# A change to a kernel

A Trainium2 kernel in Tile. Each change is traced through the code before it is run; then its result is given, and at the end why.

## The inputs

From the reference program:

~~~python
D_MODEL = 2048
BATCH = 1
SEQ = 512
DEPTH = 2
HEAD_DIM = 128
RET_HEADS = 6
RET_W = RET_HEADS * HEAD_DIM
RET_CHUNK = 128
DIFF_HEADS = 4
DIFF_QK = HEAD_DIM // 2
DIFF_W = DIFF_HEADS * HEAD_DIM
Q_BLOCK = 128
LRU_W = 768
LRU_BLOCKS = 8
LRU_BW = LRU_W // LRU_BLOCKS
CONV_W = 4
LRU_C = 8.0
D_MIX = RET_W + DIFF_W + LRU_W
SPLIT_SIZES = (RET_W, RET_W, RET_W, RET_W,
               DIFF_W, DIFF_W, DIFF_W, DIFF_W,
               LRU_W, LRU_W)
D_IN = sum(SPLIT_SIZES)
ROPE_THETA = 10000.0
EPS = 1e-6
kernel_name = "hybrid_retention_diffattn_rglru_block"
_drawn_inputs = setup_inputs
def setup_inputs(seed: int = 0) -> dict:
    key = jax.random.key(seed)
    ks = jax.random.split(key, 20)
    f32 = jnp.float32
    x = jax.random.normal(ks[0], (BATCH, SEQ, D_MODEL), f32)
    positions = jnp.broadcast_to(jnp.arange(SEQ, dtype=jnp.int32), (BATCH, SEQ))
    pre_norm_g = 1.0 + 0.05 * jax.random.normal(ks[1], (DEPTH, D_MODEL), f32)
    w_in = jax.random.normal(ks[2], (DEPTH, D_MODEL, D_IN), f32) * (D_MODEL ** -0.5)
    diff_lambda_q1 = 0.1 * jax.random.normal(ks[3], (DEPTH, DIFF_QK), f32)
    diff_lambda_k1 = 0.1 * jax.random.normal(ks[4], (DEPTH, DIFF_QK), f32)
    diff_lambda_q2 = 0.1 * jax.random.normal(ks[5], (DEPTH, DIFF_QK), f32)
    diff_lambda_k2 = 0.1 * jax.random.normal(ks[6], (DEPTH, DIFF_QK), f32)
    diff_subln_g = 1.0 + 0.05 * jax.random.normal(ks[7], (DEPTH, HEAD_DIM), f32)
    lru_conv_w = jax.random.normal(ks[8], (DEPTH, CONV_W, LRU_W), f32) * (CONV_W ** -0.5)
    lru_conv_b = 0.01 * jax.random.normal(ks[9], (DEPTH, LRU_W), f32)
    lru_wa = jax.random.normal(ks[10], (DEPTH, LRU_BLOCKS, LRU_BW, LRU_BW), f32) * (LRU_BW ** -0.5)
    lru_ba = 0.01 * jax.random.normal(ks[11], (DEPTH, LRU_W), f32)
    lru_wx = jax.random.normal(ks[12], (DEPTH, LRU_BLOCKS, LRU_BW, LRU_BW), f32) * (LRU_BW ** -0.5)
    lru_bx = 0.01 * jax.random.normal(ks[13], (DEPTH, LRU_W), f32)
    u = jax.random.uniform(ks[14], (DEPTH, LRU_W), f32, minval=0.9, maxval=0.999)
    s = u ** (1.0 / LRU_C)
    lru_lambda = jnp.log(s) - jnp.log1p(-s)
    w_out = jax.random.normal(ks[15], (DEPTH, D_MIX, D_MODEL), f32) * (D_MIX ** -0.5)
    post_norm_g = 1.0 + 0.05 * jax.random.normal(ks[16], (DEPTH, D_MODEL), f32)
    return {"x": x, "positions": positions, "pre_norm_g": pre_norm_g, "w_in": w_in,
            "diff_lambda_q1": diff_lambda_q1, "diff_lambda_k1": diff_lambda_k1,
            "diff_lambda_q2": diff_lambda_q2, "diff_lambda_k2": diff_lambda_k2,
            "diff_subln_g": diff_subln_g, "lru_conv_w": lru_conv_w, "lru_conv_b": lru_conv_b,
            "lru_wa": lru_wa, "lru_ba": lru_ba, "lru_wx": lru_wx, "lru_bx": lru_bx,
            "lru_lambda": lru_lambda, "w_out": w_out, "post_norm_g": post_norm_g}
def setup_inputs(seed=0):
    import zlib
    import numpy as np
    out = dict(_drawn_inputs(seed))
    spreads = {}
    factors = {'lru_ba': 49.682, 'lru_bx': 29.224}
    for name, (base, spread) in spreads.items():
        noise = np.random.default_rng([zlib.crc32(name.encode()), seed]).standard_normal(out[name].shape)
        drawn = base * np.exp(spread * noise) if base else spread * noise
        out[name] = __import__('jax').numpy.asarray(drawn.astype(out[name].dtype))
    for name, factor in factors.items():
        out[name] = (out[name] * factor).astype(out[name].dtype)
    return out
~~~

## The kernel

This version passes the check below. Parts that the changes do not touch are left out, as marked.

~~~python
import math
from collections import deque
from itertools import chain
from contextlib import ExitStack
from fractions import Fraction
import numpy as np
import concourse.bass as bass
import concourse.tile as tile
from concourse import mybir
from concourse._compat import with_exitstack
F32 = mybir.dt.float32
F32R = mybir.dt.float32r
# ... lines 13 to 16 left out
AX = mybir.AxisListType
PSUM = bass.MemoryType.PSUM
DRAM = bass.MemoryType.DRAM
P = 128
DM = 2048
S = 512
DEPTH = 2
NK = DM // P
NT = S // P
D_MIX = 2048
RET_H = 6
DIFF_H = 4
LRU_W = 768
# ... lines 30 to 44 stand in the diff
_INV_RET = [
    1065353216, 1063071321, 1061099790, 1059396409, 1057924709, 1056341746, 1054144565, 1052246229,
    1050606087, 1049189025, 1047353397, 1045237791, 1043409929, 1041830679, 1040466226, 1038387316,
# ... lines 48 to 60 left out
def _pieces(scale, bits, count):
    rest = Fraction(62831853071795864769252867665590057683943387987502, 10 ** 49) * scale
    unit = Fraction(2) ** int(rest).bit_length()
    out = []
    for _ in range(count):
        unit /= 2 ** bits
        q = rest // unit * unit
        rest -= q
# ... lines 69 to 77 stand in the diff
    V, A, G, T = nc.vector, nc.scalar, nc.gpsimd, nc.tensor
    ctx.enter_context(tc.manual_schedule(engines={mybir.EngineType.SP}))
    const = ctx.enter_context(tc.tile_pool(name="const", bufs=1))
    up = ctx.enter_context(tc.tile_pool(name="up", bufs=NU))
    wp = ctx.enter_context(tc.tile_pool(name="wp", bufs=WBUFS))
    tp = ctx.enter_context(tc.tile_pool(name="tp", bufs=8))
    pb = ctx.enter_context(tc.tile_pool(name="pb", bufs=4, space=PSUM))
    pm = ctx.enter_context(tc.tile_pool(name="pm", bufs=3, space=PSUM))
    pa = ctx.enter_context(tc.tile_pool(name="pa", bufs=1, space=PSUM))
    dp = ctx.enter_context(tc.tile_pool(name="dp", bufs=1, space=DRAM))
    uid = [0]
    def nm(s):
        uid[0] += 1
        return f"{s}_{uid[0]}"
    def U(s, dt=F32):
        return up.tile([P, S], dt, tag="u", name=nm(s))
    def tiny(s, n):
        t = tp.tile([P, 32], F32, tag="tiny", name=nm(s))
        return t[:, :n]
    def SM(s):
        return pm.tile([P, S], F32, tag="sm", name=nm(s))
# ... lines 99 to 104 stand in the diff
    mret = cmt[:, CM_RET:CM_RET + P]
    pp = []
    for l in range(DEPTH):
        pp.append(const.tile([P, PP_N], F32, name=f"pp{l}"))
    nc.scalar.dma_start(pp[0], ppar[0])
    mhalf = const.tile([P, 8], F32, name="mhalf")
    G.memset(mhalf, -0.5)
# ... lines 112 to 139 stand in the diff
        for _ in range(n):
            for g in list(side)[:1]:
                try:
                    next(g)
                except StopIteration:
                    side.remove(g)
# ... lines 146 to 192 stand in the diff
    sin_d = const.tile([P, S], F32, name="sin_d")
    magic = 12582912.0
    def tables():
        pi_ = U("posi", I32)
        nc.sync.dma_start(pi_, pos.rearrange("b s -> (b s)").partition_broadcast(P))
        nc.sync.dma_start(cpt, cp)
        nc.sync.dma_start(pp[1], ppar[1])
# ... lines 200 to 255 left out
    ssy = const.tile([P, NT, 4], F32, name="ssy")
    msy = const.tile([P, NT], F32, name="msy")
    rstd = const.tile([P, NT], F32, name="rstd")
    junk = const.tile([P, S], F32, name="junk")
    lamneg = const.tile([P, DEPTH], F32, name="lamneg")
    lruc = const.tile([P, DEPTH, LRU_T], F32, name="lruc")
    subg = const.tile([P, DEPTH], F32, name="subg")
# ... lines 263 to 266 left out
    def layer_params(l):
        lam_init = 0.8 - 0.6 * math.exp(-0.3 * l)
        lq = U("lq")
        nc.sync.dma_start(lq[:, :256], lamqk[l].partition_broadcast(P))
        d = tiny("dots", 2)
        for j in range(2):
            V.tensor_tensor(lq[:, 256 + 64 * j:320 + 64 * j], lq[:, 128 * j:128 * j + 64],
                            lq[:, 128 * j + 64:128 * j + 128], op=ALU.mult)
            V.tensor_reduce(d[:, j:j + 1], lq[:, 256 + 64 * j:320 + 64 * j], op=ALU.add, axis=AX.X)
        yield
        two = tiny("two", 8)
        V.memset(two, 2.0)
        log2e = 1.4426950408889634
        V.tensor_scalar(d, d, log2e, None, op0=ALU.mult)
        e = tiny("e", 2)
        G.tensor_tensor(e, two[:, :2], d, op=ALU.pow)
        yield
        V.tensor_tensor(lamneg[:, l:l + 1], e[:, 1:2], e[:, 0:1], op=ALU.subtract)
        V.tensor_scalar(lamneg[:, l:l + 1], lamneg[:, l:l + 1], -lam_init, None, op0=ALU.add)
        V.tensor_scalar(subg[:, l:l + 1], pp[l][:, PP_SUB:PP_SUB + 1], 1.0 - lam_init, None, op0=ALU.mult)
        lam = pp[l][:, PP_LAM:PP_LAM + LRU_T]
        na = tiny("na", LRU_T)
        V.tensor_scalar(na, lam, -1.0, None, op0=ALU.mult)
        V.tensor_tensor(na, na, lam, op=ALU.min)
        V.tensor_scalar(na, na, log2e, None, op0=ALU.mult)
        u = tiny("u", LRU_T)
        G.tensor_tensor(u, two[:, :LRU_T], na, op=ALU.pow)
        yield
        den = tiny("den", LRU_T)
        V.tensor_scalar(den, u, 2.0, None, op0=ALU.add)
        V.reciprocal(den, den)
        V.tensor_tensor(u, u, den, op=ALU.mult)
        s2 = tiny("s2", LRU_T)
        V.tensor_tensor(s2, u, u, op=ALU.mult)
        acc = tiny("acc", LRU_T)
        V.tensor_scalar(acc, s2, 1.0 / 19, 1.0 / 17, op0=ALU.mult, op1=ALU.add)
        for n in (15, 13, 11, 9, 7, 5, 3, 1):
            V.tensor_tensor(acc, acc, s2, op=ALU.mult)
            V.tensor_scalar(acc, acc, 1.0 / n, None, op0=ALU.add)
        V.tensor_tensor(acc, acc, u, op=ALU.mult)
        mn = tiny("mn", LRU_T)
        V.tensor_scalar(mn, lam, 0.0, None, op0=ALU.min)
        V.scalar_tensor_tensor(acc, acc, -2.0, mn, op0=ALU.mult, op1=ALU.add)
        V.tensor_scalar(lruc[:, l, :], acc, 8.0, None, op0=ALU.mult)
        yield
    def layer_rstd(st):
        ss = tiny("ss", NT)
        V.tensor_reduce(ss, ssx, op=ALU.add, axis=AX.X)
        rsqrt_mean(rstd, ss, DM, NT)
        yield
        ps = SM("rsb")
        for tb in range(NT):
# ... lines 319 to 325 left out
    def lead(n):
        for _ in range(n):
            yield
    def ready():
        prepared[0] = True
        yield
# ... lines 332 to 334 left out
    def rope(st, raw, dst, key, kind):
        yield from wait_ready()
# ... lines 337 to 345 left out
        (G if kind == 'ret' else V).tensor_tensor(raw, raw, t2, op=ALU.add)
# ... lines 347 to 351 left out
    def stack(st, nat, h, kind):
        lo_, hi_ = slice(0, 64), slice(64, 128)
# ... lines 354 to 372 left out
    def evac_rope(st, ps, dst, key, kind):
        raw = U("qk")
        V.tensor_tensor(raw, ps, st["rsb"], op=ALU.mult)
        side.append(rope(st, raw, dst, key, kind))
    def diff_attention(l, st):
        dv = st["dv"]
        st["dod"] = {}
        units = [(i, h) for i in range(NT) for h in range(DIFF_H)]
        s0s, s1s, wts, accs, pws = {}, {}, {}, {}, {}
        def stage_a(i, h):
# ... lines 383 to 401 left out
            for c, sums in ((0, s0s[i]), (1, s1s[i])):
                p = U("pr")
                A.activation(p[:, :n], sc[c][:, :n], AF.Exp, bias=mx[:, c:c + 1], scale=0.125,
                             accum_out=sums[:, h:h + 1])
# ... lines 406 to 411 left out
        def stage_b(i, h):
# ... lines 413 to 417 left out
            wt = U("wT")
            A.copy(wt[:, :n], ps[:, :n])
            wts[i, h] = wt
        def stage_c(i, h):
            if h == 0:
                accs[i] = pa.tile([P, S], F32, tag="acc", name=nm("acc"))
            wt = wts.pop((i, h))
# ... lines 425 to 427 left out
            if h == DIFF_H - 1:
# ... lines 429 to 432 left out
                ss = tiny("dss", 4)
# ... lines 434 to 444 left out
        for n in range(len(units) + 2):
            if n < len(units):
                stage_a(*units[n])
            if 0 <= n - 1 < len(units):
                stage_b(*units[n - 1])
            if 0 <= n - 2 < len(units):
                stage_c(*units[n - 2])
# ... lines 452 to 463 stand in the diff
        return s
    def evac_dg(st):
        def f(tb, ps):
            s = silu_gate(ps, tb, S, "dgs")
            V.scalar_tensor_tensor(s, ps, rstd[:, tb:tb + 1], s, op0=ALU.mult, op1=ALU.mult)
            st["dg"][tb] = s
        return f
    def diff_final(l, st):
        for tb in range(NT):
            V.tensor_tensor(st["dod"][tb], st["dod"][tb], st["dg"][tb], op=ALU.mult)
        yield
        for h in range(DIFF_H):
# ... lines 476 to 485 stand in the diff
        wts = []
        for g in range(2):
            raw, hi, lo = U("gwr"), U("gwh", F32R), U("gwl", F32R)
            nw = 4 * BW
            nc.sync.dma_start(raw[:BW, :nw], gw[l, hf, g])
            A.copy(hi[:BW, :nw], raw[:BW, :nw])
            V.tensor_tensor(lo[:BW, :nw], raw[:BW, :nw], hi[:BW, :nw], op=ALU.subtract)
            wts.append((hi, lo))
# ... lines 494 to 496 left out
        for j in range(3):
            t = 3 * hf + j
            lx = st["lx"][t]
# ... lines 500 to 508 left out
            lo = U("xl", F32R)
# ... lines 510 to 515 left out
        for g in range(2):
            wh, wl = wts[g]
            for b in range(4):
                ps = SM("gate")
                cols = slice(b * BW, (b + 1) * BW)
# ... lines 521 to 554 left out
    def evac_lx(st, ps, t):
        o = U("lx")
        V.tensor_tensor(o, ps, st["rsb"], op=ALU.mult)
        st["lx"][t] = o
    def evac_lg(st, ps, t):
        o = U("lg")
        V.tensor_tensor(o, ps, st["rsb"], op=ALU.mult)
        s = U("lgs")
# ... lines 563 to 579 stand in the diff
                     start=True, stop=True)
        pk = SM("rk")
        for n in range(NT - 1):
            T.transpose(pk[:, n * P:(n + 1) * P], k[:, n * P:(n + 1) * P], ident)
        sT = U("sT")
        V.scalar_tensor_tensor(sT.rearrange("p (n i) -> p n i", n=NT), ps.rearrange("p (n i) -> p n i", n=NT),
                               cpt[:, CP_KW + h:CP_KW + h + 1], mret[:, None, :].to_broadcast([P, NT, P]),
                               op0=ALU.mult, op1=ALU.mult)
        kn = U("kn")
        A.activation(kn[:, :384], pk[:, :384], AF.Identity, scale=cpt[:, CP_KD + h:CP_KD + h + 1])
# ... lines 590 to 609 left out
        A.activation(sq, po, AF.Square)
        ss = tiny("rss", 4)
        V.tensor_reduce(ss, sq.rearrange("p (n e) -> p n e", n=NT), op=ALU.add, axis=AX.X)
        V.tensor_scalar(ss, ss, cpt[:, CP_G2 + h:CP_G2 + h + 1], EPS, op0=ALU.mult, op1=ALU.add)
        f = tiny("rf", 4)
        G.tensor_tensor(f, ss, mhalf[:, :4], op=ALU.pow)
        V.tensor_scalar(f, f, cpt[:, CP_G1 + h:CP_G1 + h + 1], None, op0=ALU.mult)
        o = U("ro")
# ... lines 618 to 664 stand in the diff
                st["xr"][tb, n] = t
                if n % 2:
                    yield
    def squares(st, tbs):
        for t in tbs:
            for q in range(4):
# ... lines 671 to 700 stand in the diff
        rs, y, xr = st["ry"][tb], st["y"][tb, n], st["xr"].pop((tb, n))
        if last and n == 3:
            A.activation(y, y, AF.Identity, scale=rs)
            G.tensor_tensor(y, y, xr, op=ALU.add)
        else:
            V.scalar_tensor_tensor(y, y, rs, xr, op0=ALU.mult, op1=ALU.add)
# ... lines 707 to 746 stand in the diff
                i = base + b
                if i < 6:
                    evac_lx(st, ps, i)
                else:
# ... lines 751 to 784 stand in the diff
        xts[k] = U("xT")
        nc.sync.dma_start(xts[k], xt[k * P:(k + 1) * P, :])
    def start_h(k):
        hi, lo = U("hhi", F32R), U("hlo", F32R)
        g = pp[0][:, PP_G + k:PP_G + k + 1]
# ... lines 790 to 795 stand in the diff
        for k in range(NK):
            j = int(k % NPOOL == 1)
            sq = U("xsq")
            A.activation(sq, xts[k], AF.Square)
            if j in acc:
                (V, G)[j].tensor_tensor(acc[j], acc[j], sq, op=ALU.add)
            else:
                acc[j] = sq
            if k % 2:
                yield
        ps = SM("ssx")
        for tb in range(NT):
            for j in range(2):
                T.matmul(ps[:, tb:tb + 1], lhsT=acc[j][:, tb * P:(tb + 1) * P], rhs=ones,
                         start=(j == 0), stop=(j == 1))
        V.tensor_copy(ssx[:, :, 0], ps[:, :NT])
        V.memset(ssx[:, :, 1:], 0.0)
        yield from layer_rstd(st)
# ... lines 814 to 816 left out
    for n in range(NWARM):
        T.matmul(wps, lhsT=warm[:, :P], rhs=warm, start=(n == 0), stop=(n == NWARM - 1))
    V.tensor_copy(junk[:, :1], wps[:, :1])
    for k in range(NK):
        if k % 2 == 0 and k // 2 in XLEAD:
            ensure(XLEAD[k // 2])
        if k > 1:
            load_xt(k)
        start_h(k)
# ... lines 826 to 844 stand in the diff
    f32 = np.float32
    idx = np.arange(P, dtype=np.float64)
    lg = np.log1p(-np.power(2.0, -5.0 - np.arange(RET_H)))
    cp = np.zeros((P, CP_N), f32)
    cp[:64, CP_INV] = np.array(_INV_RET, np.uint32).view(f32)
    cp[64:96, CP_INV] = np.array(_INV_DIFF, np.uint32).view(f32)
    cp[96:128, CP_INV] = np.array(_INV_DIFF, np.uint32).view(f32)
    cp[:, CP_SGN] = np.where(np.arange(P) >= 96, -1.0, 1.0)
# ... lines 853 to 863 left out
def _lru_order():
    order = []
    for hf in range(2):
# ... lines 867 to 870 left out
def _param_block(inp, lru):
    f32 = np.float32
    pp = np.zeros((DEPTH, P, PP_N), f32)
# ... lines 874 to 876 left out
    for col, name in ((PP_CB, "lru_conv_b"), (PP_BA, "lru_ba"), (PP_BX, "lru_bx"), (PP_LAM, "lru_lambda")):
        v = np.asarray(inp[name])[:, lru]
        pp[:, :, col:col + LRU_T] = v.reshape(DEPTH, LRU_T, P).transpose(0, 2, 1)
    pp[:, :, PP_SUB] = np.asarray(inp["diff_subln_g"])
    for g, name in enumerate(("lru_ba", "lru_bx")):
        for hf in range(2):
            pp[:, :BW, PP_SB + 2 * g + hf] = np.asarray(inp[name])[:, (4 * hf + 3) * BW:(4 * hf + 4) * BW]
    return pp
def _gate_blocks(inp):
# ... lines 886 to 891 stand in the diff
    return w.transpose(0, 4, 1, 3, 2, 5).reshape(d, c // S, r // (2 * P), P, 2 * S)
def kernel(**inputs):
    import concourse.bacc as _bacc
    from concourse.bass_utils import run_bass_kernel_spmd as _run
    cp, cm = _constants()
# ... lines 897 to 904 stand in the diff
        "in_xt": x[0].T,
        "in_pos": np.asarray(inputs["positions"]),
        "in_ppar": _param_block(inputs, lru),
        "in_lamqk": lam,
        "in_w_in": _chunks(w_in[:, :, cols]),
        "in_gw": _gate_blocks(inputs),
        "in_w_out": _chunks(w_out[:, rows, :]),
        "in_postg": np.asarray(inputs["post_norm_g"]),
# ... lines 913 to 917 left out
    args = [nc.dram_tensor(k, v.shape, mybir.dt.from_np(v.dtype), kind="ExternalInput").ap()
            for k, v in arrays.items()]
    args.append(nc.dram_tensor("out_0", (1, S, DM), F32, kind="ExternalOutput").ap())
# ... lines 921 to 924 left out
~~~

## The check

Each version is built for the chip and then run in the instruction-level simulator with its race detector on. The run must end, and the outputs must be finite and agree with the reference within bounds. A version can fail by a data race, a semaphore race, a deadlock, NaN or inf, wrong values, a read of memory that it has not written, or a refusal by the build. The simulator fills memory that was never written with NaN and refuses most reads of bytes that still belong to an earlier tile. Tile gives a tile its slot at its first write; tiles of one tag take their slots in the order in which the code first writes them, while other ready work may be reordered; a deadlock over slots is found when the kernel is built. The race detector takes semaphore waits and drains, with what follows from them, as order. Queue order serves between TensorE's matmuls and transposes, except in the row-tile case below; on another engine it does not order a compute instruction's write after an earlier compute instruction's read, whatever the distance. It also counts as data races, when nothing orders them, two engines on one PSUM bank and 32-partition quadrant, reads included; two matmuls from different row tiles of one tiling mode into one bank and quadrant; and two Pool instructions in which different Q7 cores both read or both write the same 16 partitions, the cores being counted from each operand's start partition. A wait on an engine's compute instruction covers its earlier compute instructions. Most reads of SBUF or PSUM bytes last written under another tensor's name are refused, padding included.

## Change 1, to the kernel above

~~~diff
--- before.py
+++ after.py
@@ -30,15 +30,16 @@
 LRU_T = LRU_W // P
 BW = 96
 EPS = 1e-6
-NU = 77
+NU = 75
 WBUFS = 3
+RBUFS = 4
 NWARM = 9
 NPOOL = 4
 LEAD, SLEAD, RLEAD = 4, 8, 6
-DEFER = 3
 HP = 300
 XLEAD = {0: 0, 1: 1, 2: 2, 4: 3, 5: 4, 6: 5}
-C_RQ, C_RV, C_RG, C_DQ, C_DK, C_DV, C_DG, C_LX = 0, 1536, 2304, 3072, 3584, 4096, 4608, 5120
+(G_DV, G_V, G_G, G_VG, G_DQ, G_DK, G_LX, G_LX1, G_LX2, G_R0, G_R1, G_R2, G_DG) = range(13)
+K_LRU, K_RET, K_DIFF = (0, 1, 8, 9, 2, 3), (10, 11, 4, 5, 12, 13), (6, 7, 14, 15)
 PP_G, PP_CW, PP_CB, PP_BA, PP_BX, PP_LAM, PP_SUB, PP_SB, PP_N = 0, 16, 40, 46, 52, 58, 64, 65, 69
 CP_INV, CP_SGN, CP_KW, CP_KD, CP_G1, CP_G2, CP_N = 0, 1, 2, 8, 14, 20, 26
 CM_ID, CM_RET, CM_DIFF, CM_N = 0, 128, 256, 768
@@ -69,9 +70,17 @@
         out.append(float(q))
     return out
 class Pass:
-    def __init__(self, form, wsrc, kts, banks, act, evac, defer=False):
-        self.form, self.wsrc, self.kts = form, wsrc, kts
-        self.banks, self.act, self.evac, self.defer = banks, act, evac, defer
+    def __init__(self, form, wsrc, act, evac):
+        self.form, self.wsrc, self.act, self.evac = form, wsrc, act, evac
+class Pair:
+    def __init__(self, w1, w2, act, sums, out1, out2):
+        self.w, self.act, self.sums, self.out = (w1, w2), act, sums, (out1, out2)
+        self.x, self.b22 = {}, {}
+A11_B11, A12_B21, S1_T1, S2_T2, S4_B22, S3_T3, A22_T4 = range(7)
+SUM_OF = {S1_T1: 0, S2_T2: 1, S4_B22: 3, S3_T3: 2}
+UNITS = ([(A11_B11, c) for c in range(4)] + [(A12_B21, c) for c in range(4)] + [(S1_T1, c) for c in range(4)]
+         + [(s, c) for c in range(4) for s in (S2_T2, S4_B22)]
+         + [(S3_T3, c) for c in range(4)] + [(A22_T4, c) for c in range(4)])
 @with_exitstack
 def tile_hybrid_trunk(ctx, tc, x, xt, pos, ppar, lamqk, w_in, gw, w_out, postg, cp, cm, out):
     nc = tc.nc
@@ -99,6 +108,9 @@
     x2 = x.rearrange("b s d -> (b s) d")
     out2 = out.rearrange("b s d -> (b s) d")
     xs = dp.tile([S, DM], F32, name="xs")
+    sums_in = [dp.tile([4, 4, 2, P, S], F32, name=f"sums_in{l}") for l in range(DEPTH)]
+    sums_out = [dp.tile([4, 4, 2, P, S], F32, name=f"sums_out{l}") for l in range(DEPTH)]
+    vg = [dp.tile([S, 3 * S], F32, name=f"vg{l}") for l in range(DEPTH)]
     cmt = const.tile([P, CM_N], F32, name="cmt")
     cpt = const.tile([P, CP_N], F32, name="cpt")
     ident = cmt[:, CM_ID:CM_ID + P]
@@ -112,28 +124,73 @@
     ones = const.tile([P, 1], F32, name="ones")
     G.memset(ones, 1.0)
     A.activation(ones, ones, AF.Identity)
-    passes = []
-    chunk_list = []
-    chunk_tiles = {}
+    units = []
+    unit_tiles = {}
     loaded = [0]
     last_copy = [None]
-    def load_chunk(i):
-        p, c = chunk_list[i]
-        raw = wp.tile([P, 2, S], F32, tag="raw", name=nm("raw"))
-        hi = wp.tile([P, 2, S], F32R, tag="whi", name=nm("whi"))
-        lo = wp.tile([P, 2, S], F32R, tag="wlo", name=nm("wlo"))
-        src = p.wsrc[c].rearrange("p (k c) -> p k c", k=2)
-        for a, b in (((0, 1), (1, 2)) if i == 0 else ((0, 2),)):
-            if i == 0:
-                load_xt(a)
-            nc.sync.dma_start(raw[:, a:b, :], src[:, a:b, :])
-            last_copy[0] = A.copy(hi[:, a:b, :], raw[:, a:b, :])
-            V.tensor_tensor(lo[:, a:b, :], raw[:, a:b, :], hi[:, a:b, :], op=ALU.subtract)
-        chunk_tiles[i] = (hi, lo)
+    def load_raw(src):
+        raw = wp.tile([P, 2, S], F32, tag="raw", name=nm("raw"), bufs=RBUFS)
+        nc.sync.dma_start(raw, src.rearrange("p (k c) -> p k c", k=2))
+        return raw
+    def split_tiles():
+        return (wp.tile([P, 2, S], F32R, tag="whi", name=nm("whi")),
+                wp.tile([P, 2, S], F32R, tag="wlo", name=nm("wlo")))
+    def split(hi, lo, raw):
+        last_copy[0] = A.copy(hi, raw)
+        V.tensor_tensor(lo, raw, hi, op=ALU.subtract)
+    def load_first(p):
+        src = p.wsrc[0].rearrange("p (k c) -> p k c", k=2)
+        raw = wp.tile([P, 2, S], F32, tag="raw", name=nm("raw"), bufs=RBUFS)
+        hi, lo = split_tiles()
+        for a in range(2):
+            load_xt(a)
+            nc.sync.dma_start(raw[:, a:a + 1, :], src[:, a:a + 1, :])
+            split(hi[:, a:a + 1, :], lo[:, a:a + 1, :], raw[:, a:a + 1, :])
+        return hi, lo
+    def load_pair_unit(p, s, c):
+        w1, w2 = p.w
+        sums = None
+        if s in SUM_OF:
+            sums = U("sh", F32R), U("sl", F32R)
+            assert (SUM_OF[s], c) in p.sums.written
+            for part in range(2):
+                nc.sync.dma_start(sums[part].bitcast(F32), p.sums.dram[SUM_OF[s], c, part])
+        hi, lo = split_tiles()
+        if s in (A11_B11, S1_T1, S2_T2, A22_T4):
+            if s == A11_B11:
+                p.x[c] = [U("wx"), U("wx")]
+                for kk in range(2):
+                    nc.sync.dma_start(p.x[c][kk], w1[c][:, kk * S:(kk + 1) * S])
+            else:
+                raw = load_raw(w2[c] if s == S1_T1 else w2[c + 4] if s == S2_T2 else w1[c + 4])
+                if s == S2_T2:
+                    p.b22[c] = raw
+                for kk in range(2):
+                    G.tensor_tensor(p.x[c][kk], p.x[c][kk], raw[:, kk, :], op=ALU.add)
+            for kk in range(2):
+                split(hi[:, kk, :], lo[:, kk, :], p.x[c][kk])
+            if s == A22_T4:
+                del p.x[c]
+        elif s == S3_T3:
+            raw, more = load_raw(w2[c]), load_raw(w2[c + 4])
+            G.tensor_tensor(raw, raw, more, op=ALU.add)
+            split(hi, lo, raw)
+        else:
+            split(hi, lo, p.b22.pop(c) if s == S4_B22 else load_raw(w1[c + 4]))
+        return hi, lo, sums
     def ensure(i):
-        while loaded[0] <= min(i, len(chunk_list) - 1):
+        while loaded[0] <= min(i, len(units) - 1):
+            n = loaded[0]
+            p, u = units[n]
             with tc.high_priority(HP):
-                load_chunk(loaded[0])
+                if isinstance(p, Pair):
+                    unit_tiles[n] = load_pair_unit(p, *u)
+                elif n == 0:
+                    unit_tiles[n] = load_first(p)
+                else:
+                    hi, lo = split_tiles()
+                    split(hi, lo, load_raw(p.wsrc[u]))
+                    unit_tiles[n] = hi, lo
             loaded[0] += 1
     side = deque()
     def pump(n=1):
@@ -146,47 +203,135 @@
     def drain():
         while side:
             pump()
-    cbase = [0]
+    ubase = [0]
     def run_pass(p):
-        nb = len(p.banks)
-        ps = {b: pb.tile([P, S], F32, tag="big", name=nm("big")) for b in p.banks}
-        nch = len(p.kts) // 2
-        base = cbase[0]
-        cbase[0] += nch
-        cnt = {b: 0 for b in p.banks}
-        total = len(p.kts) * 3
+        ps = {b: pb.tile([P, S], F32, tag="big", name=nm("big")) for b in range(4)}
+        base = ubase[0]
+        ubase[0] += 8
         def mm(c, b):
-            hi, lo = chunk_tiles[base + c]
+            hi, lo = unit_tiles[base + c]
             for kk in range(2):
-                ah, al = p.act[p.kts[2 * c + kk]]
-                for wt, at in ((hi, ah), (hi, al), (lo, ah)):
+                ah, al = p.act[2 * c + kk]
+                for n, (wt, at) in enumerate(((hi, ah), (hi, al), (lo, ah))):
                     if p.form == "A":
                         lhsT, rhs = wt[:, kk, b * P:(b + 1) * P], at
                     else:
                         lhsT, rhs = at[:, b * P:(b + 1) * P], wt[:, kk, :]
-                    T.matmul(ps[b], lhsT=lhsT, rhs=rhs, start=(cnt[b] == 0), stop=(cnt[b] == total - 1))
-                    cnt[b] += 1
-            if cnt[b] == total:
+                    T.matmul(ps[b], lhsT=lhsT, rhs=rhs, start=(c == kk == n == 0), stop=(c == 7 and kk == 1 and n == 2))
+            if c == 7:
                 with tc.high_priority(HP):
                     p.evac(b, ps[b])
-        order = []
-        rest = 0
-        if p.defer:
-            order += [(c, b) for c in range(DEFER) for b in p.banks[:2]]
-            order += [(c, b) for b in p.banks[2:] for c in range(DEFER)]
-            rest = DEFER
-        tail = nch - (2 if nb == 4 else 3)
-        for c in range(rest, tail):
-            order += [(c, b) for b in p.banks]
-        for b in p.banks:
-            order += [(c, b) for c in range(tail, nch)]
+        order = [(c, b) for c in range(6) for b in range(4)]
+        order += [(c, b) for b in range(4) for c in (6, 7)]
         for n, (c, b) in enumerate(order):
-            ensure(base + max(c, n // nb) + 2)
+            ensure(base + max(c, n // 4) + 2)
             mm(c, b)
             if n % 2 == 1:
                 pump()
-        for c in range(nch):
-            del chunk_tiles[base + c]
+        for c in range(8):
+            del unit_tiles[base + c]
+    def run_pair(p, begin=()):
+        base = ubase[0]
+        ubase[0] += len(UNITS)
+        ps, c1, c5 = {}, {}, {}
+        lo_, hi_ = slice(0, 256), slice(256, 512)
+        def stationary(s, c, kk, part, sums):
+            if s in SUM_OF:
+                return sums[part][:, kk * 256:(kk + 1) * 256]
+            k = 2 * c + kk + (0 if s == A11_B11 else 8)
+            return p.act[k][part][:, hi_ if s == A22_T4 else lo_]
+        def evac(s, t, x):
+            o1, o2 = p.out
+            if s == A11_B11:
+                c1[t] = U("c1")
+                A.copy(c1[t], x)
+            elif s == A12_B21:
+                e = U("e")
+                V.tensor_tensor(e, x, c1[t], op=ALU.add)
+                o1(t, e)
+            elif s == S1_T1:
+                c5[t] = U("c5")
+                A.copy(c5[t], x)
+            elif s == S2_T2:
+                V.tensor_tensor(c1[t], x, c1[t], op=ALU.subtract)
+                V.tensor_tensor(c5[t], c5[t], c1[t], op=ALU.add)
+            elif s == S4_B22:
+                e = U("e")
+                V.tensor_tensor(e, x, c5[t], op=ALU.add)
+                o2(t, e)
+            elif s == S3_T3:
+                V.tensor_tensor(c5[t], c5[t], x, op=ALU.subtract)
+                V.tensor_tensor(c1[t], x, c1[t], op=ALU.subtract)
+                o2(2 + t, c5.pop(t))
+            else:
+                V.tensor_tensor(c1[t], x, c1[t], op=ALU.add)
+                o1(2 + t, c1.pop(t))
+        for n, (s, c) in enumerate(UNITS):
+            if (s, c) in begin:
+                side.append(begin[s, c]())
+            ensure(base + n + 3)
+            hi, lo, sums = unit_tiles.pop(base + n)
+            for t in range(2):
+                if c == 0:
+                    ps[s, t] = pb.tile([P, S], F32, tag="big", name=nm("big"))
+                for kk in range(2):
+                    ah, al = (stationary(s, c, kk, part, sums)[:, t * P:(t + 1) * P] for part in range(2))
+                    for m, (wt, at) in enumerate(((hi, ah), (hi, al), (lo, ah))):
+                        T.matmul(ps[s, t], lhsT=at, rhs=wt[:, kk, :], start=(c == kk == m == 0),
+                                 stop=(c == 3 and kk == 1 and m == 2))
+                if c == 3:
+                    with tc.high_priority(HP):
+                        evac(s, t, ps.pop((s, t)))
+            pump(2)
+    class Sums:
+        def __init__(self, dram, f):
+            self.dram, self.f, self.made, self.written = dram, f, {}, set()
+        def make(self, c, n, eng):
+            f, made = self.f, self.made
+            t = made[c, n] = U("sf")
+            def minus(dst, a, b):
+                if isinstance(a, tuple):
+                    eng.tensor_tensor(dst, a[0], b, op=ALU.subtract)
+                    eng.tensor_tensor(dst, dst, a[1], op=ALU.add)
+                else:
+                    eng.tensor_tensor(dst, a, b, op=ALU.subtract)
+            for kk in range(2):
+                cols = slice(kk * 256, (kk + 1) * 256)
+                (a11, a21), (a12, a22) = f[2 * c + kk], f[2 * c + kk + 8]
+                if n == 0:
+                    minus(t[:, cols], a21, a22)
+                elif n == 1:
+                    minus(t[:, cols], a11, made[c, 0][:, cols])
+                elif n == 2:
+                    minus(t[:, cols], a11, a21)
+                else:
+                    minus(t[:, cols], a12, made[c, 1][:, cols])
+            hi, lo = U("sfh", F32R), U("sfl", F32R)
+            A.copy(hi, t)
+            eng.tensor_tensor(lo, t, hi, op=ALU.subtract)
+            for part, x in enumerate((hi, lo)):
+                nc.gpsimd.dma_start(self.dram[n, c, part], x.bitcast(F32))
+            self.written.add((n, c))
+            if n == 3:
+                del made[c, 0], made[c, 1], made[c, 3]
+            if n == 2:
+                del made[c, 2]
+                for k in (2 * c, 2 * c + 1, 2 * c + 8, 2 * c + 9):
+                    del f[k]
+        def rest(self, eng):
+            for c in range(4):
+                for n in (1, 3):
+                    self.make(c, n, eng)
+                    yield
+            for c in range(4):
+                self.make(c, 2, eng)
+                yield
+        def chunk(self, c, eng):
+            for n in (0, 1, 3, 2):
+                self.make(c, n, eng)
+                yield
+    def halves(x):
+        return x[:, :256], x[:, 256:]
     cos_r = const.tile([P, S], F32, name="cos_r")
     sin_r = const.tile([P, S], F32, name="sin_r")
     cos_d = const.tile([P, S], F32, name="cos_d")
@@ -452,12 +597,34 @@
             yield
             if units[min(n, 15)][0] >= 2:
                 yield
-    def evac_dv(st):
-        def f(tb, ps):
-            t = U("dv")
-            A.activation(t, ps, AF.Identity, scale=rstd[:, tb:tb + 1])
-            st["dv"][tb] = t
+    def out_dv(st):
+        def f(tb, e):
+            def task():
+                A.activation(e, e, AF.Identity, scale=rstd[:, tb:tb + 1])
+                st["dv"][tb] = e
+                yield
+            side.append(task())
         return f
+    def out_vg(l, block, gate0):
+        def f(tb, e):
+            def task():
+                r = rstd[:, tb:tb + 1]
+                if gate0:
+                    V.tensor_scalar(e[:, :gate0], e[:, :gate0], r, None, op0=ALU.mult)
+                if gate0 < S:
+                    s = U("rgs")
+                    A.activation(s[:, gate0:], e[:, gate0:], AF.Sigmoid, scale=r)
+                    V.scalar_tensor_tensor(e[:, gate0:], e[:, gate0:], r, s[:, gate0:], op0=ALU.mult, op1=ALU.mult)
+                nc.gpsimd.dma_start(vg[l][tb * P:(tb + 1) * P, block * S:(block + 1) * S], e)
+                yield
+            side.append(task())
+        return f
+    def load_vg(l, h, gate):
+        t = U("rvg")
+        col = (gate * S + h * P) if h < 4 else 2 * S + gate * 256 + (h - 4) * P
+        nc.sync.dma_start(t.rearrange("p (n e) -> p n e", n=NT),
+                          vg[l].rearrange("(n p) c -> p n c", p=P)[:, :, col:col + P])
+        return t
     def silu_gate(ps, tb, width, name):
         s = U(name)
         A.activation(s[:, :width], ps, AF.Sigmoid, scale=rstd[:, tb:tb + 1])
@@ -476,10 +643,9 @@
             ps = SM("dT")
             for tb in range(NT):
                 T.transpose(ps[:, tb * P:(tb + 1) * P], st["dod"][tb][:, h * P:(h + 1) * P], ident)
-            hi, lo = U("mhi", F32R), U("mlo", F32R)
-            A.activation(hi, ps, AF.Identity, scale=subg[:, l:l + 1])
-            V.scalar_tensor_tensor(lo, ps, subg[:, l:l + 1], hi, op0=ALU.mult, op1=ALU.subtract)
-            st["mix"][6 + h] = (hi, lo)
+            m = U("mf")
+            A.activation(m, ps, AF.Identity, scale=subg[:, l:l + 1])
+            mixed(l, st, K_DIFF[h], m)
             yield
     def lru_half(l, st, hf):
         pr = pp[l]
@@ -563,17 +729,16 @@
         A.activation(s, o, AF.Sigmoid)
         G.tensor_tensor(s, s, o, op=ALU.mult)
         st["lg"][t] = s
-    def lru_final(st):
+    def lru_final(l, st):
         for t in range(LRU_T):
             m = st["lh"][t]
             V.tensor_tensor(m, m, st["lg"][t], op=ALU.mult)
-            hi, lo = U("mhi", F32R), U("mlo", F32R)
-            A.copy(hi, m)
-            V.tensor_tensor(lo, m, hi, op=ALU.subtract)
-            st["mix"][10 + t] = (hi, lo)
+            mixed(l, st, K_LRU[t], m)
             yield
     def ret_head(l, st, h):
-        q, k, v = st["rq"][h], st["rk"][h], st["rv"][h]
+        v = load_vg(l, h, 0)
+        yield
+        q, k = st["rq"][h], st["rk"][h]
         ps = SM("rs")
         for n in range(NT):
             T.matmul(ps[:, n * P:(n + 1) * P], lhsT=k[:, n * P:(n + 1) * P], rhs=q[:, n * P:(n + 1) * P],
@@ -618,47 +783,36 @@
         V.tensor_tensor(o.rearrange("p (n e) -> p n e", n=NT), po.rearrange("p (n e) -> p n e", n=NT),
                         f[:, :, None].to_broadcast([P, NT, P]), op=ALU.mult)
         st["ro"][h] = o
-        del st["rq"][h], st["rk"][h], st["rv"][h]
+        del st["rq"][h], st["rk"][h]
         yield
     def ret_all(l, st, heads):
         for h in heads:
             yield from ret_head(l, st, h)
-    def ret_final(st, heads):
+    def ret_final(l, st, heads):
         for h in heads:
+            g = load_vg(l, h, 1)
+            yield
             o = st["ro"].pop(h)
-            G.tensor_tensor(o, o, st["rg"][h], op=ALU.mult)
+            G.tensor_tensor(o, o, g, op=ALU.mult)
             ps = SM("rT")
             for tb in range(NT):
                 T.transpose(ps[:, tb * P:(tb + 1) * P], o[:, tb * P:(tb + 1) * P], ident)
-            hi, lo = U("mhi", F32R), U("mlo", F32R)
-            A.copy(hi, ps)
-            V.tensor_tensor(lo, ps, hi, op=ALU.subtract)
-            st["mix"][h] = (hi, lo)
+            m = U("mf")
+            A.copy(m, ps)
+            mixed(l, st, K_RET[h], m)
             yield
-    def evac_rvg(st, items):
-        def f(tb, ps):
-            gl = [j for j, (kind, h) in enumerate(items) if kind == "g"]
-            if gl:
-                g0, g1 = gl[0] * P, (gl[-1] + 1) * P
-                s = silu_gate(ps[:, g0:g1], tb, g1 - g0, "rgs")
-            for j, (kind, h) in enumerate(items):
-                d = st["rv" if kind == "v" else "rg"]
-                if h not in d:
-                    d[h] = U("r" + kind)
-                dst = d[h][:, tb * P:(tb + 1) * P]
-                src = ps[:, j * P:(j + 1) * P]
-                if kind == "v":
-                    if j % 2:
-                        A.activation(dst, src, AF.Identity, scale=rstd[:, tb:tb + 1])
-                    else:
-                        V.tensor_scalar(dst, src, rstd[:, tb:tb + 1], None, op0=ALU.mult)
-                else:
-                    V.scalar_tensor_tensor(dst, src, rstd[:, tb:tb + 1], s[:, j * P - g0:(j + 1) * P - g0],
-                                           op0=ALU.mult, op1=ALU.mult)
-        return f
-    def load_x(l, st):
+    def mixed(l, st, k, m):
+        hi, lo = U("mhi", F32R), U("mlo", F32R)
+        A.copy(hi, m)
+        V.tensor_tensor(lo, m, hi, op=ALU.subtract)
+        st["mix"][k] = (hi, lo)
+        st["mf"][k] = halves(m)
+        c = k % 8 // 2
+        if all(n in st["mf"] for n in (2 * c, 2 * c + 1, 2 * c + 8, 2 * c + 9)):
+            side.appendleft(st["sums_out"].chunk(c, G))
+    def load_x(l, st, half):
         src = x2 if l == 0 else xs
-        for tb in range(NT):
+        for tb in (2 * half, 2 * half + 1):
             for n in range(4):
                 t = U("xr")
                 nc.sync.dma_start(t, src[tb * P:(tb + 1) * P, n * S:(n + 1) * S])
@@ -671,30 +825,36 @@
                 A.activation(junk, st["y"][t, q], AF.Square, accum_out=ssx[:, t, q:q + 1])
                 if q % 2:
                     yield
-    def evac_y(l, st, n):
-        def f(tb, ps):
-            y = U("y")
-            A.activation(junk, ps, AF.Square, accum_out=ssy[:, tb, n:n + 1])
+    def out_y(l, st, n):
+        def f(tb, y):
+            A.activation(junk, y, AF.Square, accum_out=ssy[:, tb, n:n + 1])
             st["y"][tb, n] = y
-            if n == 3:
+            here = [m for m in range(4) if (tb, m) in st["y"]]
+            if len(here) == 4:
                 ms = tiny("sy", 1)
-                V.scalar_tensor_tensor(ms, ssy[:, tb, 3:4], 1.0 / DM, msy[:, tb:tb + 1], op0=ALU.mult, op1=ALU.add)
+                V.scalar_tensor_tensor(ms, ssy[:, tb, n:n + 1], 1.0 / DM, msy[:, tb:tb + 1], op0=ALU.mult, op1=ALU.add)
                 st["ry"][tb] = tiny("ry", 1)
                 G.tensor_tensor(st["ry"][tb], ms, mhalf[:, :1], op=ALU.pow)
-            V.tensor_tensor(y, ps, st["pg"][n], op=ALU.mult)
-            if n == 2:
+            V.tensor_tensor(y, y, st["pg"][n], op=ALU.mult)
+            if len(here) == 3:
                 ss = tiny("sy", 1)
-                V.tensor_reduce(ss, ssy[:, tb, :3], op=ALU.add, axis=AX.X)
+                V.tensor_tensor(ss, ssy[:, tb, 0:1], ssy[:, tb, 1:2], op=ALU.add)
+                V.tensor_tensor(ss, ss, ssy[:, tb, n:n + 1], op=ALU.add)
                 V.tensor_scalar(msy[:, tb:tb + 1], ss, 1.0 / DM, EPS, op0=ALU.mult, op1=ALU.add)
-            if n == 3 and l == DEPTH - 1:
+            if len(here) == 4 and l == DEPTH - 1:
                 for q in range(4):
                     finish(l, st, tb, q)
-            elif n == 3:
-                if tb % 2:
-                    for q in range(4):
-                        for t in (tb - 1, tb):
-                            finish(l, st, t, q)
-                    side.append(squares(st, (tb - 1, tb)))
+            elif len(here) == 4 and tb % 2:
+                for q in (0, 2, 1, 3):
+                    for t in (tb - 1, tb):
+                        finish(l, st, t, q)
+                    turn(l, st, tb // 2, q)
+                if tb == 3:
+                    nx = st["next"]["sums_in"]
+                    for c in range(4):
+                        nx.make(c, 0, V)
+                    side.append(nx.rest(G))
+                side.append(squares(st, (tb - 1, tb)))
         return f
     def finish(l, st, tb, n):
         last = l == DEPTH - 1
@@ -707,40 +867,48 @@
         dst = out2 if last else xs
         eng = nc.sync if last and tb >= 2 else nc.gpsimd
         eng.dma_start(dst[tb * P:(tb + 1) * P, n * S:(n + 1) * S], y)
-        if not last:
-            hn = st["next"]["h"]
+    def turn(l, st, half, n):
+        hn, fn = st["next"]["h"], st["next"]["f"]
+        cols = slice(half * 256, half * 256 + 256)
+        for jj in range(2):
             ps = SM("hT")
-            for j in range(4):
-                T.transpose(ps[:, j * P:(j + 1) * P], y[:, j * P:(j + 1) * P], ident)
-            for j in range(4):
-                k = 4 * n + j
+            for j in range(2):
+                for i in range(2):
+                    y = st["y"][2 * half + i, n]
+                    T.transpose(ps[:, j * 256 + i * P:j * 256 + (i + 1) * P],
+                                y[:, (2 * jj + j) * P:(2 * jj + j + 1) * P], ident)
+            fb = U("hf") if half else None
+            for j in range(2):
+                k = 4 * n + 2 * jj + j
                 if k not in hn:
                     hn[k] = (U("hhi", F32R), U("hlo", F32R))
-                hi, lo = (t[:, tb * P:(tb + 1) * P] for t in hn[k])
+                hi, lo = (t[:, cols] for t in hn[k])
                 g = pp[l + 1][:, PP_G + k:PP_G + k + 1]
-                A.activation(hi, ps[:, j * P:(j + 1) * P], AF.Identity, scale=g)
-                V.scalar_tensor_tensor(lo, ps[:, j * P:(j + 1) * P], g, hi, op0=ALU.mult, op1=ALU.subtract)
+                src = ps[:, j * 256:(j + 1) * 256]
+                if half:
+                    f = fb[:, j * 256:(j + 1) * 256]
+                    A.activation(f, src, AF.Identity, scale=g)
+                    fn[k] = (tuple(t[:, :256].bitcast(F32) for t in hn[k]), f)
+                A.activation(hi, src, AF.Identity, scale=g)
+                V.scalar_tensor_tensor(lo, src, g, hi, op0=ALU.mult, op1=ALU.subtract)
     def new_state():
         return {k: {} for k in ("h", "dq", "dk", "dqs", "dks", "dv", "dg", "lx", "lg", "lh", "rq", "rk", "rv", "rg", "ro",
-                                "mix", "y", "ry", "xr", "pg")}
+                                "mix", "y", "ry", "xr", "pg", "f", "mf")}
     states = [new_state() for _ in range(DEPTH)]
+    for l in range(DEPTH):
+        states[l]["sums_in"] = Sums(sums_in[l], states[l]["f"])
+        states[l]["sums_out"] = Sums(sums_out[l], states[l]["mf"])
     for l in range(DEPTH - 1):
         states[l]["next"] = states[l + 1]
-    allk = list(range(NK))
-    outk = list(range(10, 16)) + list(range(0, 10))
     layer_passes = []
     for l in range(DEPTH):
         st = states[l]
         W = w_in[l]
-        tbs = list(range(NT))
-        def A_(c0, evac):
-            return Pass("A", W[c0 // S], allk, tbs, st["h"], evac)
-        def B_(c0, evac, defer=False):
-            return Pass("B", W[c0 // S], allk, tbs, st["h"], evac, defer)
-        def ev_rq(st, base):
+        def A_(g, evac):
+            return Pass("A", W[g], st["h"], evac)
+        def ev_r(st, p):
             def f(b, ps):
-                i = base + b
-                evac_rope(st, ps, st["rq"] if i < 6 else st["rk"], i % 6, "ret")
+                evac_rope(st, ps, st["rk"] if b % 2 else st["rq"], 2 * p + b // 2, "ret")
             return f
         def ev_l(st, base):
             def f(b, ps):
@@ -751,34 +919,30 @@
                     evac_lg(st, ps, i - 6)
             return f
         seq = [
-            (B_(C_DV, evac_dv(st), l > 0), []),
-            (A_(C_DQ, lambda b, ps, st=st: evac_rope(st, ps, st["dq"], b, "dq")), []),
-            (A_(C_DK, lambda b, ps, st=st: evac_rope(st, ps, st["dk"], b, "dk")),
+            (A_(G_DQ, lambda b, ps, st=st: evac_rope(st, ps, st["dq"], b, "dq")), []),
+            (Pair(W[G_DV], W[G_V], st["h"], st["sums_in"], out_dv(st), out_vg(l, 0, S)), []),
+            (Pair(W[G_G], W[G_VG], st["h"], st["sums_in"], out_vg(l, 1, 0), out_vg(l, 2, 256)), []),
+            (A_(G_DK, lambda b, ps, st=st: evac_rope(st, ps, st["dk"], b, "dk")),
              [lambda st=st, l=l: diff_attention(l, st)]),
-            (A_(C_LX, ev_l(st, 0)), [lambda st=st, l=l: lru_half(l, st, 0)]),
-            (A_(C_LX + 512, ev_l(st, 4)), [lambda st=st, l=l: lru_half(l, st, 1)]),
-            (A_(C_LX + 1024, ev_l(st, 8)), [lambda st=st: lru_final(st)]),
-            (A_(C_RQ, ev_rq(st, 0)), []),
-            (A_(C_RQ + 512, ev_rq(st, 4)), []),
-            (A_(C_RQ + 1024, ev_rq(st, 8)), []),
-            (B_(C_RV, evac_rvg(st, [("v", 0), ("v", 1), ("v", 2), ("v", 3)])),
-             [lambda st=st, l=l: ret_all(l, st, range(4))]),
-            (B_(C_RV + 512, evac_rvg(st, [("v", 4), ("v", 5), ("g", 0), ("g", 1)])),
-             [lambda st=st, l=l: ret_all(l, st, (4, 5))]),
-            (B_(C_RV + 1024, evac_rvg(st, [("g", 2), ("g", 3), ("g", 4), ("g", 5)])),
-             [lambda st=st: ret_final(st, range(6))]),
-            (B_(C_DG, evac_dg(st)), [lambda st=st, l=l: diff_final(l, st)]),
+            (A_(G_LX, ev_l(st, 0)), [lambda st=st, l=l: lru_half(l, st, 0)]),
+            (A_(G_LX1, ev_l(st, 4)), [lambda st=st, l=l: lru_half(l, st, 1)]),
+            (A_(G_LX2, ev_l(st, 8)), [lambda st=st, l=l: lru_final(l, st)]),
+            (A_(G_R0, ev_r(st, 0)), [lambda st=st, l=l: ret_all(l, st, (0, 1))]),
+            (A_(G_R1, ev_r(st, 1)), [lambda st=st, l=l: ret_all(l, st, (2, 3)),
+                                     lambda st=st, l=l: ret_final(l, st, (0, 1))]),
+            (A_(G_R2, ev_r(st, 2)), [lambda st=st, l=l: ret_all(l, st, (4, 5)),
+                                     lambda st=st, l=l: ret_final(l, st, range(2, 6))]),
+            (Pass("B", W[G_DG], st["h"], evac_dg(st)), [lambda st=st, l=l: diff_final(l, st)]),
         ]
+        if l:
+            seq[0:3] = seq[1:3] + seq[0:1]
         WO = w_out[l]
-        for n in range(4):
-            groups = [tbs] if n < 3 else [[0, 1], [2, 3]]
-            for g in groups:
-                seq.append((Pass("B", WO[n], outk, g, st["mix"], evac_y(l, st, n)), []))
+        for n in (0, 2):
+            seq.append((Pair(WO[n], WO[n + 1], st["mix"], st["sums_out"], out_y(l, st, n), out_y(l, st, n + 1)), []))
         layer_passes.append(seq)
         for p, _ in seq:
-            passes.append(p)
-            for c in range(len(p.kts) // 2):
-                chunk_list.append((p, c))
+            for u in (UNITS if isinstance(p, Pair) else range(8)):
+                units.append((p, u))
     st = states[0]
     xts = {}
     def load_xt(k):
@@ -790,6 +954,14 @@
         A.activation(hi, xts[k], AF.Identity, scale=g)
         V.scalar_tensor_tensor(lo, xts[k], g, hi, op0=ALU.mult, op1=ALU.subtract)
         st["h"][k] = (hi, lo)
+    def start_sums():
+        for c in range(4):
+            for k in (2 * c, 2 * c + 1, 2 * c + 8, 2 * c + 9):
+                G.tensor_scalar(xts[k], xts[k], pp[0][:, PP_G + k:PP_G + k + 1], None, op0=ALU.mult)
+                st["f"][k] = halves(xts.pop(k))
+            st["sums_in"].make(c, 0, G)
+            yield
+        yield from st["sums_in"].rest(G)
     def start_norm():
         nc.sync.dma_start(cmt, cm)
         acc = {}
@@ -826,19 +998,19 @@
     for l in range(DEPTH):
         st = states[l]
         if l == 0:
-            side.append(chain(start_norm(), lead(LEAD), tables(), layer_params(0), layer_params(1), ready()))
+            side.append(chain(start_norm(), start_sums(), tables(), layer_params(0), layer_params(1), ready()))
         else:
             side.append(chain(lead(RLEAD), layer_rstd(st)))
         for i, (p, tasks) in enumerate(layer_passes[l]):
-            if i == 13:
+            if i >= 11:
                 drain()
-            if i in (13, 14, 15, 16):
-                n = i - 13
-                st["pg"][n] = U("pg")
-                nc.sync.dma_start(st["pg"][n], postg[l, n * S:(n + 1) * S].partition_broadcast(P))
-            if i == 15:
-                side.append(load_x(l, st))
-            run_pass(p)
+                for n in (2 * i - 22, 2 * i - 21):
+                    st["pg"][n] = U("pg")
+                    nc.sync.dma_start(st["pg"][n], postg[l, n * S:(n + 1) * S].partition_broadcast(P))
+            if i == 12:
+                run_pair(p, {(A12_B21, 0): lambda st=st, l=l: load_x(l, st, 0), (A22_T4, 1): lambda st=st, l=l: load_x(l, st, 1)})
+            else:
+                (run_pair if isinstance(p, Pair) else run_pass)(p)
             for t in tasks:
                 side.append(t())
 def _constants():
@@ -886,6 +1058,19 @@
     w = np.stack([np.asarray(inp["lru_wa"]), np.asarray(inp["lru_wx"])], axis=1)
     w = w.reshape(DEPTH, 2, 2, 4, BW, BW)
     return w.transpose(0, 2, 1, 4, 3, 5).reshape(DEPTH, 2, 2, BW, 4 * BW)
+def _columns(lru):
+    rq, rk, rv, rg, dq, dk, dv, dg, lx, lg = np.split(
+        np.arange(6656), np.cumsum([768, 768, 768, 768, 512, 512, 512, 512, 768]))
+    head = [(rq[h * P:(h + 1) * P], rk[h * P:(h + 1) * P]) for h in range(RET_H)]
+    return np.concatenate([dv, rv[:S], rg[:S], rv[S:], rg[S:], dq, dk, lx[lru], lg[lru],
+                           *[x for qk in head for x in qk], dg])
+def _rows(lru):
+    tiles = {}
+    for t, k in enumerate(K_LRU):
+        tiles[k] = D_MIX - LRU_W + lru[t * P:(t + 1) * P]
+    for h, k in enumerate(K_RET + K_DIFF):
+        tiles[k] = np.arange(h * P, (h + 1) * P)
+    return np.concatenate([tiles[k] for k in range(NK)])
 def _chunks(w):
     d, r, c = w.shape
     w = w.reshape(d, r // (2 * P), 2, P, c // S, S)
@@ -897,8 +1082,7 @@
     lru = _lru_order()
     x = np.asarray(inputs["x"])
     w_in, w_out = np.asarray(inputs["w_in"]), np.asarray(inputs["w_out"])
-    cols = np.concatenate([np.arange(C_LX), C_LX + lru, C_LX + LRU_W + lru])
-    rows = np.concatenate([D_MIX - LRU_W + lru, np.arange(D_MIX - LRU_W)])
+    cols, rows = _columns(lru), _rows(lru)
     lam = np.concatenate([np.asarray(inputs[f"diff_lambda_{n}"]) for n in ("q1", "k1", "q2", "k2")], axis=1)
     arrays = {
         "in_x": x,
~~~

### Trace

1. The diff in order.
 - Constants: `NU` 77→75, `RBUFS = 4`, new column and k maps.
 - `Pair`, the step codes and `UNITS` (28 per pair).
 - DRAM tiles `sums_in`, `sums_out`, `vg`.
 - Loaders: tags `raw`, `whi`, `wlo` and "u".
 - `run_pass` takes 8 units and 4 "big" banks; `run_pair` and `Sums` are new.
 - `out_dv` is new; `out_vg` and `load_vg` send retention v and gate through DRAM.
 - `mixed`, `load_x` by halves, `out_y`, `turn`, `start_sums`.
 - The pass list, the driver loop, `_columns`, `_rows`.

2. SBUF. One raw tile is 2·512·4 = 4096 B, and `RBUFS` adds one over three. One U tile is 2048 B, and two leave. Sum: 4096 − 4096 = 0.

3. Is the seven-product algebra right? The sums are S1 = A21−A22, S2 = A11−S1, S3 = A11−A21, S4 = A12−S2. The weight side is T1 = B11+B12, T2 = T1+B22, T4 = T2+B21, T3 = B12+B22.
 After S2, c1 = M6−M1 and c5 = M5+M6−M1 = A11(B12+B22)+(A22−A21)B22. Adding S4·B22 gives A11B12+A12B22, the upper right. `c5 - x` at S3 gives A21B12+A22B22. `x - c1` gives A21B11−A22·T2, and adding A22·T4 gives A21B11+A22B21. All four blocks are right, and `SUM_OF` maps S4 to index 3 and S3 to 2, as `make` builds them.

4. Layer 1's `f`: `turn` stores `(tuple(hi, lo), f)`, the first half as a pair. `minus` handles a tuple only as its first operand. a11 and a12 stand only there; a21 and a22 are plain. In `mixed`, `halves(m)` holds two plain APs. Deletions: `n == 3` drops 0, 1 and 3, and `n == 2` drops 2 and f. Both `rest` and `chunk` call 2 last. Holds.

5. Could the assertion on `written` fire? Layer 0: the first pass pumps 16 times. Unit 8 (S1, c=0) is loaded at n=5, after 26 pumps. `start_norm` takes 8 steps and then the rstd steps, so `make(0, 0)` comes near step 12, and the 12 steps of `rest` end before 30. Unit 12 is loaded at n=9, after 34 pumps. Layer 1: sums 0 are made directly inside `out_y`; `rest` heads the queue, and unit 12 is loaded after 18 pumps, which covers its 12 steps. Output pairs: `drain()` at i=11 ends `diff_final` and its chunk. The lookahead of pass 10 reaches only units 0 and 1 of the pair, which need no sums.

6. Is `st["rsb"]` set before the first evacuation of the DQ pass, now first? The evacuation comes at n=25, after 12 pumps; the visible part of `layer_rstd` starts at step 9 and builds rsb after its yield, at step 10. Lines 319–325 are left out; nothing printed contradicts it.

7. Residual loads. `load_x` takes 4 steps per half. The second half begins at (A22_T4, 1), unit 25. Pumps after 25 and 26 give exactly 4 steps before the evacuation at 27 pops `xr`. Is the queue otherwise empty? `squares` for half 0 enters at 19 and needs 5 pumps; units 19 to 24 give 12. So the fourth step does load (3,3). It is exact, but enough. The first half starts at unit 4 and is used at 19.

8. Row sums. For tb 0 and 1, n=2 arrives at A12 and n=3 at S4. For tb 2 and 3, n=3 arrives at S3 and n=2 at A22. `msy` adds columns 0, 1 and the third arrival; the fourth is added by `ms`. Both orders come out right. For tb=3 all four y of tb=2 exist already.

9. PSUM. "big" has 4 banks. S2 and S4 interleave with two tiles each, which is 4; S1's two tiles have been read out by `A.copy(c5[t], x)`. Each group has one bank and one start. In `turn`, four 128-column transposes fill 512 columns, and nothing accumulates.

10. Weight slots. `ensure(base+n+3)` asks for four units with three `whi` slots. Unit n+3 waits for the matmuls of n, which need nothing from it. raw: S3 holds two at once, and b22 is held from S2 to the adjacent S4, so four slots do not close a cycle.

11. U slots at the tightest place, pair 2 of layer 0, unit 19, t=1. `turn` makes 32 new h tiles. Live beside them: mix k 8–15, 16 tiles (k 0–7 ended at unit 3); pg 2; y 12; wx 8; c1 and c5 4; loaded sums of units 20–22, 6. The total is 80, above 75. Does it block for ever? The matmuls of 20–22 need no new U tile, so their 6 slots come free, leaving 74. `squares` needs no new U tile, so each y already turned is released as well, two per q. ACT and PE work is not under the manual schedule, so ready work can pass the blocked write. Unit 23's sums come later in tag order and are not needed for these releases. Tight, but a way out exists.

12. Layer 0's start: h 32, xT 16, dq 4, wx 8, c1 2, sf 4 with its two parts, rsb 1: 69 near unit 4. The xT tiles go when `n == 2` is done. Fits.

13. Columns and rows. Block 9 is rq0, rk0, rq1, rk1, matching `b % 2` and `2 * p + b // 2`. vg blocks: v0–3, gates 0–3, then v4–5 and gates 4–5; `load_vg` uses 2S+gate·256. `_rows` places tiles by `K_LRU` and `K_RET + K_DIFF`, the same keys `mixed` uses, and chunk c needs 2c, 2c+1, 2c+8, 2c+9.

14. New accesses. Sums go out by a gpsimd DMA and return by sync into `sums[part].bitcast(F32)`. The Trainium skill's DMA page says a float32r destination always casts and that casts belong to GpSimd; both sides are viewed as float32, so there is no cast. The same page says only a completion wait orders dependent DMAs; these are pool tiles, so the framework places that wait. The words were already rounded by the f32r writes. No GpSimd operand is in PSUM: `make`, `start_sums` and the x additions all use SBUF.

15. Weighing. No certain fault was found. The riskiest place is the U pool at unit 19, closed by `squares` and the matmuls of 20–22 needing no new U tile. Next is the exact four-step `load_x`, closed by `pump(2)` after units 25 and 26. The forecast is a pass, with a slot deadlock as the main alternative.

Verdict before the run: it passes the check (chance of passing: 74 in 100).

### Result

The version passed the check.

## Why change 1 passed

A near version deadlocked:

~~~text
DeadlockException: Deadlock detected!
Tile sl_1531_7188 (needed by I-7190, InstDMACopy from kernel.py::157) is waiting for a slot of tag 'u' of pool 'up' (bufs=75); all of that tag's slots are held by c1_1231_5896, c1_1232_5904, c1_1387_6616, c1_1388_6624, c5_1276_6106, c5_1277_6114, c5_1438_6842, c5_1439_6850, hhi_1491_7072, hhi_1493_7076, hhi_1496_7085, hhi_1498_7089, hhi_1501_7102, hhi_1503_7106, hhi_1506_7115, hhi_1508_7119, hhi_1511_7132, hhi_1513_7136, hhi_1516_7145, hhi_1518_7149, hhi_1521_7162, hhi_1523_7166, hhi_1526_7175, hhi_1528_7179, hlo_1492_7073, hlo_1494_7077, hlo_1497_7086, hlo_1499_7090, hlo_1502_7103, hlo_1504_7 [cut]
[cut]
~~~

From that version to this one:

~~~diff
--- before.py
+++ after.py
@@ -231,5 +231,5 @@
         for c in range(8):
             del unit_tiles[base + c]
-    def run_pair(p):
+    def run_pair(p, begin=()):
         base = ubase[0]
         ubase[0] += len(UNITS)
@@ -268,4 +268,6 @@
                 o1(2 + t, c1.pop(t))
         for n, (s, c) in enumerate(UNITS):
+            if (s, c) in begin:
+                side.append(begin[s, c]())
             ensure(base + n + 3)
             hi, lo, sums = unit_tiles.pop(base + n)
@@ -809,7 +811,7 @@
         if all(n in st["mf"] for n in (2 * c, 2 * c + 1, 2 * c + 8, 2 * c + 9)):
             side.appendleft(st["sums_out"].chunk(c, G))
-    def load_x(l, st):
+    def load_x(l, st, half):
         src = x2 if l == 0 else xs
-        for tb in range(NT):
+        for tb in (2 * half, 2 * half + 1):
             for n in range(4):
                 t = U("xr")
@@ -1007,6 +1009,7 @@
                     nc.sync.dma_start(st["pg"][n], postg[l, n * S:(n + 1) * S].partition_broadcast(P))
             if i == 12:
-                side.append(load_x(l, st))
-            (run_pair if isinstance(p, Pair) else run_pass)(p)
+                run_pair(p, {(A12_B21, 0): lambda st=st, l=l: load_x(l, st, 0), (A22_T4, 1): lambda st=st, l=l: load_x(l, st, 1)})
+            else:
+                (run_pair if isinstance(p, Pair) else run_pass)(p)
             for t in tasks:
                 side.append(t())
~~~

The easiest break is the `u` pool at the S3 units of layer 0's second output pair. Once `turn` has run for half 0, these tiles stay live:
- 32 `hhi`/`hlo`
- 16 mix tiles for k 8–15, still needed by `A22_T4`
- 2 `pg`
- 8 `wx`
- 8 `c1`/`c5`: the four current ones, and four from the first pair that `c1.pop(t)` and `c5.pop(t)` handed on as y of row blocks 2 and 3

That is 66 of `NU = 75`.

The near version ran the whole of `load_x` at the pass's start, so 8 `xr` of row blocks 2 and 3 were live too: 74. Unit 23 then needs `sums = U("sh", F32R), U("sl", F32R)`, and 76 exceeds 75. The message shows this: `sl_1531_7188` waits, and the printed holders include four `c1`, four `c5` and all 16 `hhi`. The holder list is cut, so the `xr`, `wx`, `pg` and mix shares are likely, by count.

The residuals wait for the last evacuation, which comes after unit 23. The `wx` tiles wait for the splits of units 24–27, whose raw loads come after unit 23's sum loads on SP, the engine named in `tc.manual_schedule`; that this keeps them behind the blocked load is inferred.

The line that prevents it is `(A22_T4, 1): lambda st=st, l=l: load_x(l, st, 1)`. By then the loads of units 24–27 have been traced, the two `split` calls of each unit end two `wx`, and the 8 new `xr` replace them. The slot rule comes from the stated Tile behaviour and the message.

On a chip. No chip run of this version is shown, and a pass in the simulator leaves that open.

The trace in hindsight. Step 11 decided it and looked at the right pool and pair, but it leaves `xr` out of its account. It closes on `squares` and the matmuls of units 20–22, which do not separate the two versions. The protector, the late second half, appears in steps 7 and 15 only as timing.

Step 5's "rest heads the queue" does not hold yet when `out_y` appends it, only from the start of layer 1. When `out_y` appends it, the spent second `load_x` is still first and takes one of the two pumps after unit 27. `rest` then gets 19 steps before unit 12 of layer 1 is loaded, and needs 12.

The layer 0 step numbers in steps 5 and 6 lean on left-out lines of `layer_rstd`. The pass settles them, and the doubts over slots in steps 10 to 12.

To carry over. When prefetched tiles share a slot tag with long-lived operands, count what is live when the next tile of that tag must be written. Include prefetched tiles whose only reader comes after that tile's own use.
